# Placement of the router's scratch tiles within the shared Q region

A Trainium2 kernel in raw Bass, reviewed for correctness before it was run.

## The reference

~~~python
import jax, jax.numpy as jnp
from jax import lax
import numpy as np
D_MODEL = 1024
BATCH = 1
SEQ = 256
DEPTH = 1
DEC_BATCH = 8
DEC_SEQ = 8
PAST_LEN = 2048
PAGE_SIZE = 128
MIX_WIDTH = D_MODEL
POOL_WIDTH = MIX_WIDTH // 2
POOL_WINDOWS = (2, 4, 8, 16)
POOL_GROUPS = len(POOL_WINDOWS)
POOL_GROUP_DIM = POOL_WIDTH // POOL_GROUPS
POOL_MAX = max(POOL_WINDOWS)
DN_WIDTH = MIX_WIDTH - POOL_WIDTH
DN_HEAD_DIM = 128
DN_HEADS = DN_WIDTH // DN_HEAD_DIM
CONV_W = 4
DN_CHUNK = 64
IN_WIDTH = POOL_WIDTH + 4 * DN_WIDTH + 2 * DN_HEADS
N_EXPERTS = 32
TOP_K = 4
D_FF = D_MODEL
SWIGLU_LIMIT = 7.0
SWIGLU_ALPHA = 1.702
MOE_BLOCK = 128
PLE_DIM = 256
NORM_EPS = 1e-6
kernel_name = "hybrid_pool_gdn_moe_ple_step"
def rmsnorm(x, g):
    x32 = x.astype(jnp.float32)
    y = x32 * lax.rsqrt(jnp.mean(x32 * x32, axis=-1, keepdims=True) + NORM_EPS)
    return (y * g.astype(jnp.float32)).astype(x.dtype)
def l2norm(x):
    return x * lax.rsqrt(jnp.sum(x * x, axis=-1, keepdims=True) + NORM_EPS)
def pool_mixer(u, buf, pos0, pool_w, pool_scale):
    Bn, L, _ = u.shape
    P = POOL_MAX - 1
    ext = jnp.concatenate([buf.astype(u.dtype), u], axis=1)
    cs = jnp.cumsum(ext.astype(jnp.float32), axis=1)
    cs = jnp.concatenate([jnp.zeros((Bn, 1, POOL_WIDTH), jnp.float32), cs], axis=1)
    pos = (pos0 + jnp.arange(L)).astype(jnp.float32)
    pooled = []
    for j, w in enumerate(POOL_WINDOWS):
        sl = slice(j * POOL_GROUP_DIM, (j + 1) * POOL_GROUP_DIM)
        s = cs[:, P + 1:P + 1 + L, sl] - cs[:, P + 1 - w:P + 1 - w + L, sl]
        cnt = jnp.minimum(pos + 1.0, float(w))
        pooled.append(s / cnt[None, :, None])
    pooled = jnp.concatenate(pooled, axis=-1)
    d = (pooled - u.astype(jnp.float32)).astype(u.dtype).reshape(Bn, L, POOL_GROUPS, POOL_GROUP_DIM)
    out = jnp.einsum('blgc,gcd->blgd', d, pool_w).reshape(Bn, L, POOL_WIDTH) * pool_scale
    return out, ext[:, -P:]
def chunk_gated_delta(q, k, v, g, beta, S0):
    Bn, L, H, Dk = q.shape
    Dv = v.shape[-1]
    C = min(DN_CHUNK, L)
    n = -(-L // C)
    pad = n * C - L
    def prep(t):
        t = jnp.pad(t, [(0, 0), (0, pad)] + [(0, 0)] * (t.ndim - 2))
        t = jnp.moveaxis(t, 1, 2)
        return t.reshape(t.shape[:2] + (n, C) + t.shape[3:])
    q, k, v, g, beta = prep(q), prep(k), prep(v), prep(g), prep(beta)
    g_cum = jnp.cumsum(g, axis=-1)
    causal = jnp.tril(jnp.ones((C, C), bool))
    strict = jnp.tril(jnp.ones((C, C), bool), -1)
    diff = g_cum[..., :, None] - g_cum[..., None, :]
    decay = jnp.where(causal, jnp.exp(jnp.where(causal, diff, 0.0)), 0.0)
    k_beta = k * beta[..., None]
    M = jnp.where(strict, jnp.einsum('bhnid,bhnjd->bhnij', k_beta, k) * decay, 0.0)
    A = M + jnp.eye(C, dtype=M.dtype)
    rhs = jnp.concatenate([k_beta * jnp.exp(g_cum)[..., None], v * beta[..., None]], axis=-1)
    sol = lax.linalg.triangular_solve(A, rhs, left_side=True, lower=True)
    w_c, u_c = sol[..., :Dk], sol[..., Dk:]
    qk = jnp.einsum('bhnid,bhnjd->bhnij', q, k) * decay
    q_dec = q * jnp.exp(g_cum)[..., None]
    k_dec = k * jnp.exp(g_cum[..., -1:] - g_cum)[..., None]
    g_last = jnp.exp(g_cum[..., -1])
    xs = tuple(jnp.moveaxis(t, 2, 0) for t in (w_c, u_c, q_dec, qk, k_dec, g_last))
    def step(S, inp):
        wi, ui, qi, qki, ki, gl = inp
        v_new = ui - jnp.einsum('bhcd,bhde->bhce', wi, S)
        o = jnp.einsum('bhcd,bhde->bhce', qi, S) + jnp.einsum('bhij,bhje->bhie', qki, v_new)
        S = S * gl[..., None, None] + jnp.einsum('bhcd,bhce->bhde', ki, v_new)
        return S, o
    S, o = lax.scan(step, S0, xs)
    o = jnp.moveaxis(o, 0, 2).reshape(Bn, H, n * C, Dv)[:, :, :L]
    return jnp.moveaxis(o, 1, 2), S
def gated_deltanet(qkv, z, b, a, conv_buf, S0, conv_w, a_log, dt_bias, dn_norm):
    Bn, L, _ = qkv.shape
    ext = jnp.concatenate([conv_buf.astype(qkv.dtype), qkv], axis=1)
    acc = ext[:, 0:L] * conv_w[0]
    for j in range(1, CONV_W):
        acc = acc + ext[:, j:j + L] * conv_w[j]
    conv = jax.nn.silu(acc.astype(jnp.float32))
    new_conv = ext[:, -(CONV_W - 1):]
    q, k, v = jnp.split(conv, 3, axis=-1)
    q = l2norm(q.reshape(Bn, L, DN_HEADS, DN_HEAD_DIM)) * (DN_HEAD_DIM ** -0.5)
    k = l2norm(k.reshape(Bn, L, DN_HEADS, DN_HEAD_DIM))
    v = v.reshape(Bn, L, DN_HEADS, DN_HEAD_DIM)
    beta = jax.nn.sigmoid(b.astype(jnp.float32))
    g = -jnp.exp(a_log.astype(jnp.float32)) * jax.nn.softplus(a.astype(jnp.float32) + dt_bias.astype(jnp.float32))
    o, S = chunk_gated_delta(q, k, v, g, beta, S0.astype(jnp.float32))
    o = o * lax.rsqrt(jnp.mean(o * o, axis=-1, keepdims=True) + NORM_EPS) * dn_norm.astype(jnp.float32)
    o = o * jax.nn.silu(z.astype(jnp.float32)).reshape(Bn, L, DN_HEADS, DN_HEAD_DIM)
    return o.reshape(Bn, L, DN_WIDTH).astype(qkv.dtype), new_conv, S.astype(S0.dtype)
def moe_ffn(h, router_w, router_b, w_gate, b_gate, w_up, b_up, w_down, b_down):
    shp = h.shape
    x2d = h.reshape(-1, shp[-1])
    T = x2d.shape[0]
    logits = (x2d @ router_w + router_b).astype(jnp.float32)
    top_vals, top_idx = lax.top_k(logits, TOP_K)
    gates = jax.nn.softmax(top_vals, axis=-1).reshape(-1)
    flat_e = top_idx.reshape(-1).astype(jnp.int32)
    TK = T * TOP_K
    order = jnp.argsort(flat_e, stable=True).astype(jnp.int32)
    sorted_e = flat_e[order]
    sorted_tok = order // TOP_K
    counts = jnp.bincount(flat_e, length=N_EXPERTS).astype(jnp.int32)
    padded = (counts + MOE_BLOCK - 1) // MOE_BLOCK * MOE_BLOCK
    pad_end = jnp.cumsum(padded)
    pad_start = pad_end - padded
    start = jnp.cumsum(counts) - counts
    dest = pad_start[sorted_e] + jnp.arange(TK, dtype=jnp.int32) - start[sorted_e]
    n_blocks = -(-TK // MOE_BLOCK) + N_EXPERTS
    P = n_blocks * MOE_BLOCK
    slot_tok = jnp.full((P,), T, jnp.int32).at[dest].set(sorted_tok)
    slot_gate = jnp.zeros((P,), jnp.float32).at[dest].set(gates[order])
    block_e = jnp.minimum(jnp.searchsorted(pad_end, jnp.arange(n_blocks) * MOE_BLOCK, side='right'), N_EXPERTS - 1)
    x_pad = jnp.concatenate([x2d, jnp.zeros((1, shp[-1]), x2d.dtype)], axis=0)
    xb = x_pad[slot_tok].reshape(n_blocks, MOE_BLOCK, shp[-1])
    def expert_block(args):
        xblk, e = args
        gt = jnp.minimum(xblk @ w_gate[e] + b_gate[e], SWIGLU_LIMIT)
        up = jnp.clip(xblk @ w_up[e] + b_up[e], -SWIGLU_LIMIT, SWIGLU_LIMIT)
        hid = (up + 1.0) * (gt * jax.nn.sigmoid(SWIGLU_ALPHA * gt))
        return hid @ w_down[e] + b_down[e]
    yb = lax.map(expert_block, (xb, block_e)).reshape(P, shp[-1])
    y = jax.ops.segment_sum(yb * slot_gate[:, None].astype(yb.dtype), slot_tok, num_segments=T + 1)[:T]
    return y.reshape(shp)
def hybrid_layer(x, p, pool_buf, conv_buf, ssm0, pos0, ln_mix, w_in, pool_w, pool_scale, conv_w, a_log,
                 dt_bias, dn_norm, w_out, ln_moe, router_w, router_b, w_gate, b_gate, w_up, b_up, w_down,
                 b_down, ln_ple, w_ple_gate, w_ple):
    h = rmsnorm(x, ln_mix)
    proj = h @ w_in
    o0 = POOL_WIDTH
    o1 = o0 + 3 * DN_WIDTH
    o2 = o1 + DN_WIDTH
    o3 = o2 + DN_HEADS
    u, qkv, z, b, a = proj[..., :o0], proj[..., o0:o1], proj[..., o1:o2], proj[..., o2:o3], proj[..., o3:]
    pool_out, new_pool = pool_mixer(u, pool_buf, pos0, pool_w, pool_scale)
    dn_out, new_conv, new_ssm = gated_deltanet(qkv, z, b, a, conv_buf, ssm0, conv_w, a_log, dt_bias, dn_norm)
    x = x + jnp.concatenate([pool_out, dn_out], axis=-1) @ w_out
    x = x + moe_ffn(rmsnorm(x, ln_moe), router_w, router_b, w_gate, b_gate, w_up, b_up, w_down, b_down)
    gate = jax.nn.sigmoid((rmsnorm(x, ln_ple) @ w_ple_gate).astype(jnp.float32)).astype(x.dtype)
    x = x + (p @ w_ple) * gate
    return x, new_pool, new_conv, new_ssm
def setup_inputs(seed: int = 0) -> dict:
    key = jax.random.key(seed)
    ks = iter(jax.random.split(key, 40))
    def nrm(shape, scale):
        return jax.random.normal(next(ks), shape, jnp.float32) * scale
    dt = jnp.exp(jax.random.uniform(next(ks), (DEPTH, DN_HEADS), jnp.float32, np.log(1e-3), np.log(1e-1)))
    return {
        'x_prompt': nrm((BATCH, SEQ, D_MODEL), 1.0),
        'x_sample': nrm((DEC_BATCH, DEC_SEQ, D_MODEL), 1.0),
        'state_pool': nrm((DEPTH, DEC_BATCH, POOL_MAX - 1, POOL_WIDTH), 1.0),
        'state_conv': nrm((DEPTH, DEC_BATCH, CONV_W - 1, 3 * DN_WIDTH), 1.0),
        'state_ssm': nrm((DEPTH, DEC_BATCH, DN_HEADS, DN_HEAD_DIM, DN_HEAD_DIM), 0.1),
        'p_prompt': nrm((DEPTH, BATCH, SEQ, PLE_DIM), 1.0),
        'p_sample': nrm((DEPTH, DEC_BATCH, DEC_SEQ, PLE_DIM), 1.0),
        'ln_mix': 1.0 + nrm((DEPTH, D_MODEL), 0.02),
        'w_in': nrm((DEPTH, D_MODEL, IN_WIDTH), D_MODEL ** -0.5),
        'pool_w': nrm((DEPTH, POOL_GROUPS, POOL_GROUP_DIM, POOL_GROUP_DIM), POOL_GROUP_DIM ** -0.5),
        'pool_scale': 1.0 + nrm((DEPTH, POOL_WIDTH), 0.1),
        'conv_w': nrm((DEPTH, CONV_W, 3 * DN_WIDTH), CONV_W ** -0.5),
        'a_log': jnp.log(jax.random.uniform(next(ks), (DEPTH, DN_HEADS), jnp.float32, 1.0, 16.0)),
        'dt_bias': dt + jnp.log(-jnp.expm1(-dt)),
        'dn_norm': 1.0 + nrm((DEPTH, DN_HEAD_DIM), 0.02),
        'w_out': nrm((DEPTH, MIX_WIDTH, D_MODEL), MIX_WIDTH ** -0.5),
        'ln_moe': 1.0 + nrm((DEPTH, D_MODEL), 0.02),
        'router_w': nrm((DEPTH, D_MODEL, N_EXPERTS), D_MODEL ** -0.5),
        'router_b': nrm((DEPTH, N_EXPERTS), 0.01),
        'w_gate': nrm((DEPTH, N_EXPERTS, D_MODEL, D_FF), D_MODEL ** -0.5),
        'b_gate': nrm((DEPTH, N_EXPERTS, D_FF), 0.01),
        'w_up': nrm((DEPTH, N_EXPERTS, D_MODEL, D_FF), D_MODEL ** -0.5),
        'b_up': nrm((DEPTH, N_EXPERTS, D_FF), 0.01),
        'w_down': nrm((DEPTH, N_EXPERTS, D_FF, D_MODEL), D_FF ** -0.5),
        'b_down': nrm((DEPTH, N_EXPERTS, D_MODEL), 0.01),
        'ln_ple': 1.0 + nrm((DEPTH, D_MODEL), 0.02),
        'w_ple_gate': nrm((DEPTH, D_MODEL, D_MODEL), D_MODEL ** -0.5),
        'w_ple': nrm((DEPTH, PLE_DIM, D_MODEL), PLE_DIM ** -0.5),
        'final_norm': 1.0 + nrm((D_MODEL,), 0.02),
    }
def reference(x_prompt, x_sample, state_pool, state_conv, state_ssm, p_prompt, p_sample, ln_mix, w_in,
              pool_w, pool_scale, conv_w, a_log, dt_bias, dn_norm, w_out, ln_moe, router_w, router_b,
              w_gate, b_gate, w_up, b_up, w_down, b_down, ln_ple, w_ple_gate, w_ple, final_norm):
    hp, hs = x_prompt, x_sample
    Bp = x_prompt.shape[0]
    pool_p, conv_p, ssm_p, pool_s, conv_s, ssm_s = [], [], [], [], [], []
    for i in range(DEPTH):
        lw = (ln_mix[i], w_in[i], pool_w[i], pool_scale[i], conv_w[i], a_log[i], dt_bias[i], dn_norm[i],
              w_out[i], ln_moe[i], router_w[i], router_b[i], w_gate[i], b_gate[i], w_up[i], b_up[i],
              w_down[i], b_down[i], ln_ple[i], w_ple_gate[i], w_ple[i])
        zero_pool = jnp.zeros((Bp, POOL_MAX - 1, POOL_WIDTH), x_prompt.dtype)
        zero_conv = jnp.zeros((Bp, CONV_W - 1, 3 * DN_WIDTH), x_prompt.dtype)
        zero_ssm = jnp.zeros((Bp, DN_HEADS, DN_HEAD_DIM, DN_HEAD_DIM), state_ssm.dtype)
        hp, a1, b1, c1 = hybrid_layer(hp, p_prompt[i], zero_pool, zero_conv, zero_ssm, 0, *lw)
        hs, a2, b2, c2 = hybrid_layer(hs, p_sample[i], state_pool[i], state_conv[i], state_ssm[i], PAST_LEN, *lw)
        pool_p.append(a1)
        conv_p.append(b1)
        ssm_p.append(c1)
        pool_s.append(a2)
        conv_s.append(b2)
        ssm_s.append(c2)
    y_prompt = rmsnorm(hp, final_norm)
    y_sample = rmsnorm(hs, final_norm)
    return (y_prompt, y_sample, jnp.stack(pool_p), jnp.stack(conv_p), jnp.stack(ssm_p),
            jnp.stack(pool_s), jnp.stack(conv_s), jnp.stack(ssm_s))
_drawn_inputs = setup_inputs
def setup_inputs(seed=0):
    import zlib
    import numpy as np
    out = dict(_drawn_inputs(seed))
    spreads = {}
    factors = {'dn_norm': 2.791,
     'router_b': 2.723,
     'b_gate': 8.0,
     'b_up': 27.334,
     'b_down': 8.0,
     'ln_ple': 160.231,
     'final_norm': 20.489}
    for name, (base, spread) in spreads.items():
        noise = np.random.default_rng([zlib.crc32(name.encode()), seed]).standard_normal(out[name].shape)
        drawn = base * np.exp(spread * noise) if base else spread * noise
        out[name] = __import__('jax').numpy.asarray(drawn.astype(out[name].dtype))
    for name, factor in factors.items():
        out[name] = (out[name] * factor).astype(out[name].dtype)
    return out
~~~

## The kernel before

This version failed with a data race:

~~~text
RaceCondition: Single-core race (core 0)
WRITE(q_region) without proper synchronization with prior op READ(q_region) which is PE instruction #692, but this WRITE is only synchronized with PE instructions through #690.
Prior Instruction I-2676 :  PE Matmult wait:S[drained0]>=18 out=[dt.float32@ps_set:[[4096, 128], [1, 512]]] in=[dt.float32@u_region_set+512:[[1820, 64], [1, 512]], dt.float32@q_region_set+1280:[[4164, 64], [1, 128]]] start_tensor_calc=True stop_tensor_calc=True tile_size=(64, 128) tile_position=(0, 0)  update:S[filled0]++1
Current Instruction I-4697 : DVE TensorTensor wait:S[v_step]>=152 out=[dt.float32@q_region_set+1216:[[4164, 128], [1, 96]]] in=[dt.float32@q_region_set+1024:[[4164, 128], [1, 96]], dt.float32@q_region_set+1703:[[4164, 128], [8, 3], [0, 32]]] op=AluOpType.is_equal  update:S[v_step]++1
~~~

Parts that the change does not touch are left out, as marked.

~~~python
from contextlib import ExitStack
import concourse.bass as bass
from concourse import mybir
F32 = mybir.dt.float32
I32 = mybir.dt.int32
BF16 = mybir.dt.bfloat16
ALU = mybir.AluOpType
ACT = mybir.ActivationFunctionType
AX_X = mybir.AxisListType.X
P = 128
D_MODEL = 1024
KT = D_MODEL // P
SEQ = 256
DB, DS = 8, 8
NSAMP = DB * DS
T = SEQ + NSAMP
TILES = [(0, P), (P, P), (SEQ, NSAMP)]
NT = len(TILES)
POOL_W = 512
WINDOWS = (2, 4, 8, 16)
PG = len(WINDOWS)
PH = max(WINDOWS) - 1
HEADS = 4
CONV = 4
CH = CONV - 1
QKV_T = 3 * HEADS
IN_W = POOL_W + 4 * HEADS * P + 2 * HEADS
NB_IN = 5
E = 32
TOPK = 4
FF = 1024
LIMIT = 7.0
ALPHA = 1.702
PLE = 256
EPS = 1e-6
CAP = 64
PAIRS = E // 2
TURNS = PAIRS // 2
MID = TURNS // 2
EPAD = E + 2
RING = 8
SLOT = 4096
CPM = 4
CPP = 3 * CPM
NCH = PAIRS * CPP
TURN = 2 * CPP
UEW = (PH + SEQ) + DB * (PH + DS)
QEW = (CH + SEQ) + DB * (CH + DS)
LEVELS = 7
OV_MAX = (T * TOPK - 1) // CAP
OV_PER = 4
OV_GROUPS = -(-OV_MAX // OV_PER)
OV_SLOTS = OV_PER * OV_GROUPS
OV_OFF = [CAP, CAP + P]
OV_CHUNKS = 6
IN_ORDER = [2, 1, 3, 0, 4]
VU = [12, 13, 14, 15, 0, 1, 2, 3]
NORMED = [4, 5, 6, 7, 0, 1, 2, 3]
ORDER = [0, 2, 1]
def chain(eng, own):
    counts = {}
    def step(ins, s=None, value=None):
        s = own if s is None else s
        counts[s.name] = counts.get(s.name, 0) + 1
        ins.then_inc(s, 1)
        eng.wait_ge(s, counts[s.name] if value is None else value)
    return step
def trunk_kernel(nc, d, o):
    with ExitStack() as ctx:
        def sb(name, shape, dt=F32):
            return ctx.enter_context(nc.sbuf_tensor(name, shape, dt))
        def sem(name):
            return ctx.enter_context(nc.semaphore(name))
        ring = sb("ring", [P, RING, SLOT])
        X = sb("x_resid", [P, NT * D_MODEL])
        H = sb("h_region", [P, QKV_T * T])
        HT = sb("ht_region", [P, KT * T])
        Q = sb("q_region", [P, QKV_T * QEW])
        U = sb("u_region", [P, PG * UEW])
        Z = sb("z_region", [P, 2 * D_MODEL])
        ident = sb("ident", [P, P])
        ones = sb("ones", [P, P])
        causal = sb("causal", [P, P])
        strict = sb("strict", [P, P])
        seg = sb("seg", [NSAMP, NSAMP])
        segcausal = sb("segcausal", [NSAMP, NSAMP])
        ident3 = sb("ident3", [3 * E, EPAD])
        lmask = sb("lmask", [P, LEVELS, P])
        iotaf = sb("iotaf", [P, P])
        vecs = sb("vecs", [P, 77])
        wrout = sb("wrout", [P, KT, E])
        small = sb("small", [P, 160])
        rank = sb("rank", [P, EPAD, NT])
        gate = sb("gate", [P, EPAD, NT])
        ov_off = sb("ov_off", [P, OV_SLOTS])
        ov_e = sb("ov_e", [P, OV_SLOTS], I32)
        ov_n = sb("ov_n", [P, 1], I32)
        ptmp = sb("ptmp", [P, UEW])
        iti = ptmp[:, 0:P].bitcast(I32)
        PS = ctx.enter_context(nc.psum_tensor("ps", [P, 8, 512], F32))
        x3 = X[:, :].rearrange("p (t d) -> p t d", t=NT)
        h3 = H[:, 0:NT * D_MODEL].rearrange("p (t d) -> p t d", t=NT)
        ct = H[:, :].rearrange("p (c t) -> p c t", c=QKV_T)
        hT = HT[:, :].rearrange("p (k t) -> p k t", k=KT)
        qe = Q[:, :].rearrange("p (c t) -> p c t", c=QKV_T)
        ue = U[:, :].rearrange("p (c t) -> p c t", c=PG)
        zT = Z[:, 0:PG * T].rearrange("p (c t) -> p c t", c=PG)
        ptmp2 = Z[:, PG * T:PG * T + UEW]
        wtail = Z[:, 1736:1800].rearrange("p (k c) -> p k c", k=KT)
        VEC = {"ln_mix": 0, "ln_moe": 8, "ln_ple": 16, "pool_scale": 24, "dn_norm": 28, "conv_w": 29}
        def vec(name, i=0, n=1):
            return vecs[:, VEC[name] + i:VEC[name] + i + n]
        def sm(at, *shape):
            n = 1
            for s in shape:
                n *= s
            v = small[:, at:at + n]
            return v.rearrange("p (a b) -> p a b", a=shape[0]) if len(shape) == 2 else v
        ss = sm(0, NT)
        rstd = sm(3, NT)
        beta = sm(6, NT, HEADS)
        gl = sm(18, NT, HEADS)
        gc = sm(30, NT, HEADS)
        egc = sm(42, NT, HEADS)
        kdec = sm(54, NT, HEADS)
        egl = sm(66, NT, HEADS)
        egs = sm(78, HEADS, DB)
        alog = sm(110, HEADS)
        dtb = sm(114, HEADS)
        inv16 = sm(118, 16)
        rb = small[0:E, 134:135]
        tmp12 = sm(136, NT, HEADS)
        pcol = small[:, 148:149]
        scol = small[:, 149:150]
        oss = sm(150, 4)
        sqb = [X[:, 0:T], X[:, T:2 * T]]
        rnb = [X[:, o_:o_ + T] for o_ in (640, 2304, 2624)]
        poolw = X[:, 1024:1536].rearrange("p (g d) -> p g d", g=PG)
        clast = X[:, 1536:1536 + QKV_T * DB * CH].rearrange("p (c r) -> p c r", c=QKV_T)
        ulast = X[:, 2048:2048 + PG * NSAMP].rearrange("p (c r) -> p c r", c=PG)
        convord = {c: i for i, c in enumerate([4, 5, 6, 7, 0, 1, 2, 3, 8, 9, 10, 11])}
        def prompt_cols(v, c, hist):
            return v[:, c, hist:hist + SEQ]
        def sample_cols(v, c, hist, lo=None, n=DS):
            lo = hist if lo is None else lo
            base = hist + SEQ
            return v[:, c, base:base + DB * (hist + DS)].rearrange("p (b w) -> p b w", b=DB)[:, :, lo:lo + n]
        def quads(region, n):
            return [region[0:n, i * HEADS * n:(i + 1) * HEADS * n].rearrange("p (h t) -> p h t", h=HEADS)
                    for i in range(6)]
        scratch = [quads(X[:, :], P), quads(ring[:, 4, :], P), quads(U[:, :], NSAMP)]
        kN = Q[:, 0:1536].rearrange("p (t h d) -> p t h d", t=NT, h=HEADS)
        vN = Q[:, 1536:3072].rearrange("p (t h d) -> p t h d", t=NT, h=HEADS)
        S1 = Q[:, 3072:3584].rearrange("p (h d) -> p h d", h=HEADS)
        kqS = Q[:, 3584:4096].rearrange("p (h t) -> p h t", h=HEADS)
        oN = [scratch[0][5], scratch[1][5],
              ring[0:NSAMP, 4, 3072:3584].rearrange("p (h d) -> p h d", h=HEADS)]
        qS2 = ring[0:NSAMP, 4, 3584:4096].rearrange("p (h d) -> p h d", h=HEADS)
        vmask = U[0:NSAMP, 0:1024].rearrange("p (b d) -> p b d", b=DB)
        s0 = ring[:, 7, :].rearrange("p (b h e) -> p b h e", b=DB, h=HEADS)
        tilepart = [(causal, ones, 0, P), (causal, ones, P, P), (segcausal, seg, SEQ, NSAMP)]
        st_conv = ring[0:DB * CH, 7, 0:QKV_T * P]
        st_pool = ring[0:DB * PH, 7, 1536:2048]
        vrows = ring[0:77, 7, 2048:2176]
        outrow = ring[:, 6, :]
        xg = HT[:, 0:1024]
        xgT = HT[:, 1024:2048].rearrange("p (k s) -> p k s", k=KT)
        ind = HT[0:3 * E, 2048:2176].bitcast(BF16).rearrange("p (b s) -> p b s", b=2)
        gbuf, ubuf, sbuf_, hidf = (Q[:, i * 1024:(i + 1) * 1024] for i in range(4))
        hidT = hidf.rearrange("p (k s) -> p k s", k=KT)
        ybuf = U[:, 0:1024]
        Ssel = U[:, 1024:1408].rearrange("p (t s) -> p t s", t=NT)
        Sgat = U[:, 1408:1792].rearrange("p (t s) -> p t s", t=NT)
        SgT = [H[:, 3072 + 384 * b:3456 + 384 * b].rearrange("p (t s) -> p t s", t=NT) for b in range(2)]
        bias3 = Z[0:3 * E, 0:1536].bitcast(BF16)
        biases = [bias3[:, m * FF:(m + 1) * FF] for m in range(3)]
        bias_f = ring[0:3 * E, 4, 0:3072]
        def rt(i):
            return Q[:, 1024 + i * 96:1120 + i * 96].rearrange("p (t e) -> p t e", t=NT)
        logT = Q[0:E, 0:T]
        Lg, gtm, eqm, cum, sel, exq = (rt(i) for i in range(6))
        m8 = Q[:, 1700:1724].rearrange("p (t e) -> p t e", t=NT)
        ngt = Q[:, 1724:1727]
        den = Q[:, 1727:1730]
        cnt = Q[:, 1730:1762]
        flg = Q[:, 1762:1826].rearrange("p (e b) -> p e b", b=2)
        pos = Q[:, 1826:1890]
        evec = Q[:, 1890:1954].rearrange("p (e b) -> p e b", b=2)
        ovec = Q[:, 1954:2018].rearrange("p (e b) -> p e b", b=2)
        ove_f = Q[:, 2018:2018 + OV_SLOTS]
        cmp_ = Q[:, 2048:2048 + OV_SLOTS * 64].rearrange("p (j x) -> p j x", j=OV_SLOTS)
        wple = ring[:, 0, 0:2048].rearrange("p (k f) -> p k f", k=2)
        pin = ring[:, 1, 0:768].rearrange("p (t f) -> p t f", t=NT)
        pT = ring[:, 1, 1024:1024 + 2 * T].rearrange("p (k t) -> p k t", k=2)
        wpg = ring[:, 2:4, :].rearrange("p s (k f) -> p (s k) f", k=4)
        ppb = ring[:, 4, 0:3072].rearrange("p (t f) -> p t f", t=NT)
        sg3 = Q[:, 0:3072].rearrange("p (t f) -> p t f", t=NT)
        fnb = ring[:, 1, 2048:3072]
        vecs_in = sem("vecs_in")
        x_in = [sem(f"x_in{t}") for t in range(NT)]
        win_in = [sem(f"win_in{b}") for b in range(NB_IN)]
        wtail_in = sem("wtail_in")
        smalls_in = sem("smalls_in")
        hist_in = sem("hist_in")
        wout_in = sem("wout_in")
        s0_in = sem("s0_in")
        xagain_in = [sem(f"xagain_in{t}") for t in range(NT)]
        bias_in = sem("bias_in")
        chunk_in = [sem(f"chunk_in{c}") for c in range(TURN)]
        ovch_in = [sem(f"ovch_in{c}") for c in range(OV_CHUNKS)]
        wpg_in = sem("wpg_in")
        tail_in = sem("tail_in")
        fnb_in = sem("fnb_in")
        out_done = sem("out_done")
        chunk_used = sem("chunk_used")
        ov_used = sem("ov_used")
        ov_filled = [sem(f"ov_filled{b}") for b in range(2)]
        ov_drained = [sem(f"ov_drained{b}") for b in range(2)]
        win_used = sem("win_used")
        filled = [sem(f"filled{b}") for b in range(8)]
        drained = [sem(f"drained{b}") for b in range(8)]
        consts = sem("consts")
        h_ready = sem("h_ready")
        ext_zero = sem("ext_zero")
        acc_ready = sem("acc_ready")
        ct_ready = sem("ct_ready")
        sq_ready = sem("sq_ready")
        norm_ready = sem("norm_ready")
        d_ready = sem("d_ready")
        v_step = sem("v_step")
        a_step = sem("a_step")
        g_step = sem("g_step")
        v_mark = sem("v_mark")
        a_mark = sem("a_mark")
        VM = {n: i + 1 for i, n in enumerate(
            ["ba", "sp_in", "g", "gcs"] + [f"diff{t}" for t in range(NT)] + [f"U{t}" for t in range(NT)]
            + ["kd", "rs0", "rs2", "rs1", "S2", "x20", "h20", "split", "x22", "h22", "x21", "h21", "m8", "sel", "gates", "S0", "ybuf_zero", "table",
               "sel_mid", "ybuf_zero_mid"] + [f"moe{t}" for t in range(NT)] + [f"h3{t}" for t in range(NT)] + [f"y{t}" for t in range(NT)] + [f"yout{t}" for t in range(NT)])}
        AM = {n: i + 1 for i, n in enumerate(
            ["ss", "exps", "ea", "lg", "gexp"] + [f"E{t}" for t in range(NT)]
            + [f"ss2{t}" for t in ORDER] + ["exq"] + [f"ss3{t}" for t in range(NT)] + [f"ss4{t}" for t in range(NT)])}
        g_ready = sem("g_ready")
        small_zero = sem("small_zero")
        inv_ready = sem("inv_ready")
        root_ready = sem("root_ready")
        acc_pool = sem("acc_pool")
        vmasked = sem("vmasked")
        packed = sem("packed")
        poolw_in = sem("poolw_in")
        pool_stored = sem("pool_stored")
        ssm_stored = sem("ssm_stored")
        hist_stored = sem("hist_stored")
        s0_stored = sem("s0_stored")
        v_loop = sem("v_loop")
        v_ov = sem("v_ov")
        pair_sel = sem("pair_sel")
        g_act = sem("g_act")
        sig_act = sem("sig_act")
        up_act = sem("up_act")
        y_act = sem("y_act")
        ovy_act = sem("ovy_act")
        hid_act = sem("hid_act")
        ov_sel = sem("ov_sel")
        ovg_act = sem("ovg_act")
        ovs_act = sem("ovs_act")
        ovh_act = sem("ovh_act")
        uses, fills = {}, [0] * 8
        def use(name, bank):
            uses[name] = (bank, fills[bank])
            fills[bank] += 1
        rr = [0]
        def nxt(name, banks=range(8)):
            banks = list(banks)
            use(name, banks[rr[0] % len(banks)])
            rr[0] += 1
        for n in ["vec", "sc", "sp"] + [f"hT{t}{hf}" for t in range(NT) for hf in range(2)] + ["ba"]:
            nxt(n)
        for b in IN_ORDER[:2]:
            for c in range(4):
                nxt(f"pr{4 * b + c}")
        nxt("gcs")
        nxt("egs")
        for i in range(8):
            nxt(f"pr{VU[i]}")
            nxt(f"ss{i}")
        for n in ["pr16", "npp", "nps", "pr17", "pr18", "pr19", "cnp0", "cnp1", "cnp2", "cns0", "cns1", "cns2"]:
            nxt(n)
        for g in range(PG):
            nxt(f"pm{g}")
        for t in range(NT):
            nxt(f"G{t}")
            nxt(f"kk{t}")
            nxt(f"qk{t}")
        for n in ["kqs", "T0", "kN0", "kN1", "kN2", "T1", "vN0", "vN1", "vN2", "T2"]:
            nxt(n)
        for s in range(1, LEVELS):
            ts = [t for t in range(NT) if t < 2 or s < 3]
            for t in ts:
                nxt(f"P{s}{t}")
            for t in ts:
                if s < LEVELS - 1 and (t < 2 or s < 2):
                    nxt(f"Q{s}{t}")
                nxt(f"QT{s}{t}")
            if s == 2:
                nxt("R2k")
                nxt("R2q")
        for n in ["v0", "v2", "S1", "o0", "kS1", "o2", "qS1", "v1", "oT0", "o1", "oT2", "S2",
                  "op00", "op01", "oT1", "op20", "op21", "op10", "op11"]:
            nxt(n)
        for t in ORDER:
            for hf in range(2):
                nxt(f"rT{t}{hf}")
        for n in ["ns0a", "ns0b", "ns1a", "ns1b", "lg", "lgT", "ns2a", "ns2b", "rk", "ns3a", "ns3b"]:
            nxt(n)
        bases = []
        for r_ in range(2):
            for n, b in (("ga", 6), ("gb", 7), ("xta", 6), ("xtb", 7), ("sgt", 6)):
                use(f"{n}{r_}", b)
            bases.append([n - 13 * MID * r_ for n in fills])
            for b in (6, 7):
                fills[b] += 13 * MID
            for t in range(NT):
                for hf in range(2):
                    use(f"sc{r_}{t}{hf}", 6 + hf)
        use("pT0", 0), use("pT1", 1)
        for n in ([f"pp{t}{hf}" for t in range(NT) for hf in range(2)]
                  + [f"tT{t}{hf}" for t in range(NT) for hf in range(2)]
                  + [f"pg{t}{hf}" for t in range(NT) for hf in range(2)]):
            nxt(n)
        def bank(name):
            return PS[:, uses[name][0], :]
        def can_fill(eng, name):
            b, k = uses[name]
            if k:
                eng.wait_ge(drained[b], k)
        def is_filled(eng, name):
            b, k = uses[name]
            eng.wait_ge(filled[b], k + 1)
        def is_drained(eng, name):
            b, k = uses[name]
            eng.wait_ge(drained[b], k + 1)
        def fsem(name):
            return filled[uses[name][0]]
        def dsem(name):
            return drained[uses[name][0]]
        chunk_src = {"g": d["w_gate"][0], "u": d["w_up"][0], "d": d["w_down"][0]}
        def load_chunk(eng, c, e, s):
            cc = c % CPP
            r = (cc % CPM) * 2 * P
            for a_ in range(2):
                w = chunk_src["gud"[cc // CPM]][bass.ds(e + a_, 1)]
                eng.dma_start(slot(c)[:, a_], w[:, r:r + 2 * P, :].rearrange("a (k p) f -> p (a k) f", p=P)
                              ).then_inc(s, 16)
        def slot(c):
            return ring[:, c % RING, :].rearrange("p (a k f) -> p a k f", a=2, k=2)
        def ov_chunk(e, c):
            w = chunk_src["gud"[c // 2]][bass.ds(e, 1)]
            r = (c % 2) * 4 * P
            return w[:, r:r + 4 * P, :].rearrange("a (k p) f -> p (a k) f", p=P)
        block = ctx.enter_context(nc.Block())
        @block.sync
        def _(sp):
            r = 0
            for n in ("ln_mix", "ln_moe", "ln_ple", "pool_scale", "dn_norm"):
                k = d[n].shape[1] // P
                sp.dma_start(vrows[r:r + k, :], d[n][0].rearrange("(k p) -> k p", p=P)).then_inc(vecs_in, 16)
                r += k
            sp.dma_start(vrows[r:r + CONV * QKV_T, :],
                         d["conv_w"][0].rearrange("j (c p) -> (j c) p", p=P)).then_inc(vecs_in, 16)
            for t, (t0, n) in enumerate(TILES):
                src = d["x_prompt"][0, t0:t0 + n] if t < 2 else d["x_sample"].rearrange("b s d -> (b s) d")
                sp.dma_start(x3[0:n, t, :], src).then_inc(x_in[t], 16)
            sp.dma_start(st_conv, d["state_conv"][0].rearrange("b r c -> (b r) c")).then_inc(hist_in, 16)
            sp.dma_start(st_pool, d["state_pool"][0].rearrange("b r c -> (b r) c")).then_inc(hist_in, 16)
            sp.wait_ge(small_zero, 1)
            sp.dma_start(alog, d["a_log"][0:1, :].broadcast_to([P, HEADS])).then_inc(smalls_in, 16)
            sp.dma_start(dtb, d["dt_bias"][0:1, :].broadcast_to([P, HEADS])).then_inc(smalls_in, 16)
            sp.dma_start(rb, d["router_b"][0].rearrange("(e a) -> e a", a=1)).then_inc(smalls_in, 16)
            sp.dma_start(wtail[:, :, :], d["w_in"][0, :, NB_IN * 512:IN_W].rearrange("(k p) c -> p k c", p=P)
# ... lines 380 to 541 left out
        def _(act):
# ... lines 543 to 577 left out
            def evacuate(c):
# ... lines 579 to 581 left out
                if c >= 16:
                    step(a.activation(zT[:, c - 16, :], src[:, 0:T], ACT.Silu), dsem(name), uses[name][1] + 1)
                    return
                v, cc, hist = (ue, c, PH) if c < 4 else (qe, c - 4, CH)
                step(a.activation(prompt_cols(v, cc, hist), src[:, 0:SEQ], ACT.Copy))
# ... lines 587 to 664 left out
            NSTEP = 8
# ... lines 666 to 741 left out
        def _(pe):
            mm = nc.tensor.matmul
            seen = [0] * 8
            def fill(name):
# ... lines 746 to 748 left out
                can_fill(pe, name)
                return PS[:, b, :]
            def tr(out, in_):
                n = in_.shape[0]
                return nc.tensor.transpose(out, in_, ident[0:n, 0:n])
            pe.wait_ge(consts, 1)
            pe.wait_ge(vecs_in, 16 * 6)
# ... lines 756 to 1013 left out
            def turns(lo, hi, base):
                with pe.Fori(lo, hi) as i:
                    for half in range(2):
                        pair = i * 2 + half
                        def aux(k):
                            l = 13 * half + k
                            b, m = 6 + l % 2, l // 2
                            pe.wait_ge(drained[b], base[b] + m + i * 13)
                            return PS[:, b, :], filled[b]
                        def product(c0, b0, lhs, bias):
                            for hf in range(2):
# ... lines 1025 to 1086 left out
            with pe.Fori(0, OV_GROUPS) as grp:
                with pe.If(grp * OV_PER < n_ov):
                    with pe.Fori(0, OV_PER) as jj:
                        j = grp * OV_PER + jj
                        with pe.If(j < n_ov):
                            def ovaux(k):
                                b, m = k % 2, k // 2
                                pe.wait_ge(ov_drained[b], m + 1 + j * 7)
                                return PS[:, 6 + b, :], ov_filled[b]
                            def ovproduct(c0, b0, lhs, bias):
                                for hf in range(2):
# ... lines 1098 to 1159 left out
        def _(dve):
# ... lines 1161 to 1171 left out
            def over(ap, h, m):
                n = ap.shape[0]
                return ap.unsqueeze(2).broadcast_to([n, h, m])
            def heads(ap, m):
                n = ap.shape[0]
                return ap.unsqueeze(1).broadcast_to([n, HEADS, m])
            def rsqrt_of(ap, in_, scale, eps=EPS):
                step(v.tensor_scalar(ap, in_, scale, eps, ALU.mult, ALU.add))
# ... lines 1180 to 1269 left out
            def ps4(name, n, m):
                return bank(name)[0:n, 0:HEADS * m].rearrange("p (h t) -> p h t", h=HEADS)
            for t, (t0, n) in enumerate(TILES):
                D = scratch[t][0]
# ... lines 1274 to 1445 left out
            def select(out_sem, value, half, rank_pair, gate_pair, experts):
# ... lines 1447 to 1450 left out
                ev = gate_pair.rearrange("p a t -> p t a").unsqueeze(3).broadcast_to([P, NT, 2, CAP])
                return [v.tensor_tensor, (sv, io, rv, ALU.is_equal)], [v.tensor_tensor, (gv, sv, ev, ALU.mult)], \
                    [v.tensor_copy, (ind[:, half, :].rearrange("p (a s) -> p a s", a=2),
                                     experts.unsqueeze(2).broadcast_to([3 * E, 2, CAP]))]
            def run(op):
                return op[0](*op[1])
            def scaled_turn(name, k0):
                w = vec("ln_moe", k0, 4).unsqueeze(2).broadcast_to([P, 4, P])
                return (xgT[:, k0:k0 + 4, :], name.rearrange("p (k s) -> p k s", k=4), w, ALU.mult)
            def first_pair(r_):
                e = 4 * MID * r_
# ... lines 1462 to 1491 left out
            def turns(lo, hi, base):
                with dve.Fori(lo, hi) as i:
                    VPP = 3 + 2
                    for half in range(2):
# ... lines 1496 to 1510 left out
                        def auxbank(k):
                            return PS[:, 6 + (13 * half + k) % 2, :]
                        e = i * 4 + 2 * half + 2
                        a1, a2, a3 = select(None, None, 1 - half, rank[:, bass.ds(e, 2), :], gate[:, bass.ds(e, 2), :],
# ... lines 1515 to 1613 left out
_INS = ['x_prompt', 'x_sample', 'state_pool', 'state_conv', 'state_ssm', 'p_prompt', 'p_sample', 'ln_mix', 'w_in',
        'pool_w', 'pool_scale', 'conv_w', 'a_log', 'dt_bias', 'dn_norm', 'w_out', 'ln_moe', 'router_w', 'router_b',
        'w_gate', 'b_gate', 'w_up', 'b_up', 'w_down', 'b_down', 'ln_ple', 'w_ple_gate', 'w_ple', 'final_norm']
_OUTS = [(1, SEQ, D_MODEL), (DB, DS, D_MODEL), (1, 1, PH, POOL_W), (1, 1, CH, QKV_T * P), (1, 1, HEADS, P, P),
         (1, DB, PH, POOL_W), (1, DB, CH, QKV_T * P), (1, DB, HEADS, P, P)]
def kernel(**inputs):
# ... lines 1620 to 1625 left out
    for name in _INS:
        a = _np.ascontiguousarray(inputs[name])
        arrays[f"in_{name}"] = a
        d[name] = nc.dram_tensor(f"in_{name}", a.shape, _mybir.dt.from_np(a.dtype), kind="ExternalInput").ap()
    o = [nc.dram_tensor(f"out_{i}", shape, _mybir.dt.float32, kind="ExternalOutput").ap()
         for i, shape in enumerate(_OUTS)]
    trunk_kernel(nc, d, o)
    r = _run(nc, [arrays], core_ids=[0])
    return tuple(r.results[0][f"out_{i}"] for i in range(len(_OUTS)))
~~~

## The change

The router's six working tiles (`Lg`, `gtm`, `eqm`, `cum`, `sel`, `exq`) are to sit directly after `logT` in the Q region, at columns 320 to 895, instead of 1024 to 1599. There they reuse the space of the prompt tiles' keys, which the delta-rule stage has finished with. The sample tile's keys at 1024 to 1535 stay intact, so the PE can keep running the sample state updates for heads 2 and 3 while the vector engine computes top-k, ranks and gates.

~~~diff
--- before.py
+++ after.py
@@ -175,9 +175,9 @@
         bias3 = Z[0:3 * E, 0:1536].bitcast(BF16)
         biases = [bias3[:, m * FF:(m + 1) * FF] for m in range(3)]
         bias_f = ring[0:3 * E, 4, 0:3072]
         def rt(i):
-            return Q[:, 1024 + i * 96:1120 + i * 96].rearrange("p (t e) -> p t e", t=NT)
+            return Q[:, T + i * 96:T + 96 + i * 96].rearrange("p (t e) -> p t e", t=NT)
         logT = Q[0:E, 0:T]
         Lg, gtm, eqm, cum, sel, exq = (rt(i) for i in range(6))
         m8 = Q[:, 1700:1724].rearrange("p (t e) -> p t e", t=NT)
         ngt = Q[:, 1724:1727]
~~~

## The check

The check is the build for the chip, then a run in the instruction-level simulator with its race detector on. The run must end, and the outputs must be finite and agree with the reference within bounds. The ways it can end:

A. it passes
B. a data race: two accesses to the same memory (SBUF, PSUM or DRAM) that nothing orders, a PSUM bank conflict among them
C. a semaphore race: a wait that different increments can meet, or an increment or clear that is not ordered with a wait and can change what the wait sees
D. deadlock or hang: instructions wait on each other for ever, whether the build finds the cycle, the simulator stops, or the run times out
E. NaN or inf turns up in an output or on the way
F. wrong values: finite, but they differ from the reference by more than the check allows
G. a read of memory that was never written or still holds another tile's data, or an access out of bounds
H. the build refuses the kernel: no space, an operand or instruction that the hardware rules do not allow, or a check of the builder such as low-precision accumulation
I. the chip stops the program with an error

## The review, before the run

**The reported race.** `kN = Q[:, 0:1536]` is laid out as (t, h, d). The reported read at +1280 on 64 partitions is therefore `kN` for tile 2, head 2, at columns 1280:1408. The fill order is `lg, lgT, ns2a, ns2b, rk, ns3a, ns3b`, so the head 2 and head 3 updates read columns 1280:1536 after `lgT`. DVE is ordered only behind `lgT`. The old tiles were `eqm` 1216:1312, `cum` 1312:1408, `sel` 1408:1504 and `exq` 1504:1600, and all four overlapped those reads. The reported pair was only the first of several.

**New columns.** T is 320, so the tiles become:
- `Lg` 320:416
- `gtm` 416:512
- `eqm` 512:608
- `cum` 608:704
- `sel` 704:800
- `exq` 800:896

None of them reaches 1024, so nothing in `rt` touches tile 2's keys any more.

**Overlap with the prompt keys.** The new range covers `kN` tile 0 from column 256 and most of tile 1. The fills `S1` and `S2` appear to be the PE readers of these keys, and both come well before `lg`. PE completes matmuls in order, so a wait on `lgT` also covers those reads. The ACT write of `exq` is ordered through the `m8` mark if ACT waits for it as the mark order suggests.

**Overlap with `logT`.** `logT = Q[0:E, 0:T]` ends at 320, where `Lg` begins. The transposes of `logT` may still be running without touching `Lg`.

**Overlap with other router scratch.** `m8` starts at 1700, `cnt` at 1730 and `cmp_` at 2048, so none meets the new range. `cmp_` covers 2048:3328, which includes tile 2 of `vN` (2560:3072). It belongs to the later table work and did not move.

**Overlap with the MoE buffers.** `rt` used to lie inside `ubuf` (1024:2048) and now lies inside `gbuf` (0:1024). `gbuf` is written earlier in a turn, so this is the new exposure. The first such write needs the first gate product. That product needs `xgT`, which DVE writes after the mark `S0`. `VM` places `sel` and `gates` before `S0`. The last reads of `sel` and `exq` should therefore precede `xgT` on DVE, and PE's `rk` precedes its gather. The ordering is transitive through `drained` and `filled`. The `table` work is marked after `S0`. Its named operands (`cnt`, `flg`, `pos`, `evec`, `ovec`, `cmp_`) all lie above 1024.

**Partial tile.** The reported `eqm` instruction covers 128 partitions and all 96 columns, so it also sees tile 2's rows 64 to 127. If nothing clears them, those rows now hold old prompt keys instead of old convolution data. Both were written and finite. Only 64 rows of that tile are real tokens. A zero `den` in the dead rows would be the numeric risk, and the hidden code must avoid it in either layout.

**Counts and shapes.** No semaphore, wait, bank or trip count changes. Each `rt` slice is still 96 columns split as 3 by 32, and 896 is well within the 4164 columns of Q. The build sees only new offsets.

**Least trusted place.** The sample updates still run alongside the router. `vmask = U[0:NSAMP, 0:1024]` shares columns with `ybuf = U[:, 0:1024]`. If the `ybuf_zero` step runs before DVE has consumed `ns3a`/`ns3b` or the first gather, it would race with PE's reads of `vmask`. Likewise `cmp_` must wait for the reads of `vN` tile 2. Both lines are hidden, and the previous run stopped before reaching them. Consuming the `ns3` banks, or waiting for the `ga`/`gb` fills that follow `ns3b` on PE, would order both.

Chances: A 60%, B 22%, C 2%, D 4%, E 4%, F 4%, G 2%, H 1%, I 1%.

Forecast: A

## The result

The version passed the check.

## Why

**What the earlier run decides.** The failing write at Q+1216, 96 columns wide, is `eqm` under the old `1024 + i * 96`. The read at Q+1280, 128 columns on 64 partitions, is `kN` for the sample tile, head 2. Counting the `nxt` calls puts `ns2b` at index 144, which is bank 0 with 18 earlier fills. The report shows that same bank and count in `wait:S[drained0]>=18`.

In fill order `lgT` is index 142, then `ns2a`, `ns2b`, `rk`, `ns3a`, `ns3b`. The report says DVE was ordered through PE #690 and the read was #692. That fits a DVE ordered behind `lgT` only.

**Why the move removes it.** `kN` tile 2 occupies columns 1024:1536, and heads 2 and 3 are 1280:1536. The old `eqm`, `cum`, `sel` and `exq` (1216:1600) all met those columns. With `T + i * 96` the six tiles span 320:896, so none meets tile 2's keys. The race is removed by address, and no wait changed.

Moving only the reported `eqm` would have left three overlaps. A base of 832 would have put `sel` at 1216:1312 and `exq` at 1312:1408, back on head 2. Neither was run.

**Why a wait would have been the worse repair.** The name order suggests that `rk` consumes `sel` and comes before `ns3a` on PE. If so, PE stands at `rk` waiting for `sel`. A DVE wait for `ns3b` before writing `sel` would sit ahead of that write in DVE order, and neither side could proceed. In the old layout, `sel` would also have replaced head 3's first 96 key columns before `ns3a` read them, whatever the timing. This rests on names and was not run.

**New neighbours.**
- `logT` ends at column 320 and `Lg` starts there, so they only touch.
- The new range lies on prompt keys, `kN` tile 0 from 320 and tile 1 up to 896. Their visible candidate readers, `S1` and `S2`, precede `lg` in fill order. The Trainium skill's page "PSUM — Partial Sum Buffer" states that matmuls complete in program order, so a wait on `lgT` covers earlier PE reads.
- The range now lies inside `gbuf` (0:1024) instead of `ubuf`. `VM` puts `sel` and `gates` before `S0`, which suggests the router is done before the first gate product.
- `m8`, `cnt` and the table vectors start at 1700 or later, and `cmp_` at 2048. None moved.

**Dead rows.** Rows 64 to 127 of `Lg`'s third slice now lie over prompt keys at 384:416, which belong to a tile of 128 tokens. The outputs were finite; whether those rows are cleared first, and what reads them, is in lines left out.

**What is not settled.** The waits in front of the first `Lg` write, the first `gbuf` write, `ybuf_zero` over `vmask`, and `cmp_` over `vN` are in lines left out. The pass shows that the detector found nothing there, not which line orders each. How many overflow trips `pe.If(j < n_ov)` took is also not shown; other router inputs may take others.

## On a chip

Nothing shown ran on a chip. Agreement within bounds there needs its own comparison, above all where two router logits are nearly equal. How many overflow trips a chip run takes depends on the data, as the `n_ov` tests in the code show.

## The review in hindsight

The forecast was right. The deciding step was to treat the report as one of four overlaps: it listed `eqm`, `cum`, `sel` and `exq` against head 2 and 3 reads, then checked that 320:896 misses all of 1024:1536. It also looked for what the move newly touches (`logT`, prompt keys, `gbuf`) instead of stopping at the old conflict.

One statement is wrong in detail: "The new range covers `kN` tile 0 from column 256". The range starts at 320, inside head 2 of tile 0, which itself starts at 256. It does not affect the conclusion.

The review's least trusted place was `vmask` against `ybuf` and `cmp_` against `vN`, overlaps that the change did not create and whose waits are in lines left out. The run closed both for the path it took.

## What to carry to other kernels

When a race report names one tile of a packed scratch group, turn every offset into a column range and compare the whole group with every reader still pending; here four tiles overlapped and only one was reported. Then list what the new range covers, both older data still being read and later buffers about to be written. Moving the data leaves an intended overlap of engines in place, so before adding a wait instead, check that the awaited reader does not itself stand behind the delayed writer.
